# A change to a kernel

A Trainium2 kernel in Tile for eight cores. Each change is traced through the code before it is run; then its result is given, and at the end why.

## The inputs

From the reference program:

~~~python
D_MODEL = 1024
BATCH = 1
SEQ = 512
DEPTH = 2
GRID_W = 64
CTX_LEN = 256
D_MIX = D_MODEL
CONV_W = D_MIX // 4
CONV_GROUPS = 4
CONV_K = 31
GLA_W = D_MIX // 4
GLA_HEADS = 4
GLA_DV = GLA_W // GLA_HEADS
GLA_DK = GLA_DV // 2
GLA_RANK = 16
GLA_GATE_NORM = 16.0
GLA_CHUNK = 64
ATT_W = D_MIX - CONV_W - GLA_W
HEAD_DIM = 64
N_HEADS = ATT_W // HEAD_DIM
N_KV_HEADS = 2
Q_BLOCK = 128
ROPE_BASE = 10000.0
ROT_FREQS = HEAD_DIM // 4
D_FF = 2816
N_MOD = 9
EPS = 1e-6
IN_SIZES = (CONV_W, CONV_W, GLA_HEADS * GLA_DK, GLA_HEADS * GLA_DK, GLA_W, GLA_W,
            GLA_RANK, GLA_RANK, ATT_W, N_KV_HEADS * HEAD_DIM, N_KV_HEADS * HEAD_DIM)
IN_WIDTH = sum(IN_SIZES)
kernel_name = "hymba_style_conv_gla_gqa_macaron_dit"
_drawn_inputs = setup_float32
def setup_float32(seed: int = 0) -> dict:
    key = jax.random.key(0)
    ks = jax.random.split(key, 20)
    nrm = lambda k, shape, s: jax.random.normal(k, shape, jnp.float32) * s
    D = D_MODEL
    return {
        "x": nrm(ks[0], (BATCH, SEQ, D), 1.0),
        "c": nrm(ks[1], (BATCH, D), 1.0),
        "ctx": nrm(ks[2], (BATCH, CTX_LEN, D), 1.0),
        "c_ctx": nrm(ks[3], (D,), 1.0),
        "w_ada": nrm(ks[4], (DEPTH, D, N_MOD * D), 0.5 * D ** -0.5),
        "b_ada": nrm(ks[5], (DEPTH, N_MOD * D), 0.02),
        "g_norm": 1.0 + nrm(ks[6], (DEPTH, 3, D), 0.02),
        "w_ffn_in": nrm(ks[7], (DEPTH, 2, D, 2 * D_FF), D ** -0.5),
        "w_ffn_out": nrm(ks[8], (DEPTH, 2, D_FF, D), D_FF ** -0.5),
        "w_in": nrm(ks[9], (DEPTH, D, IN_WIDTH), D ** -0.5),
        "w_out": nrm(ks[10], (DEPTH, D_MIX, D), D_MIX ** -0.5),
        "w_dw": nrm(ks[11], (DEPTH, CONV_K, CONV_W), CONV_K ** -0.5),
        "b_dw": nrm(ks[12], (DEPTH, CONV_W), 0.02),
        "conv_norm_g": 1.0 + nrm(ks[13], (DEPTH, CONV_W), 0.02),
        "conv_norm_b": nrm(ks[14], (DEPTH, CONV_W), 0.02),
        "w_gla_gate": nrm(ks[15], (DEPTH, 2, GLA_RANK, GLA_HEADS * GLA_DK), GLA_RANK ** -0.5),
        "b_gla_gate": nrm(ks[16], (DEPTH, 2, GLA_HEADS * GLA_DK), 0.1),
        "gla_norm_g": 1.0 + nrm(ks[17], (DEPTH, GLA_HEADS, GLA_DV), 0.02),
        "q_norm_g": 1.0 + nrm(ks[18], (DEPTH, HEAD_DIM), 0.02),
        "k_norm_g": 1.0 + nrm(ks[19], (DEPTH, HEAD_DIM), 0.02),
    }
def setup_float32(seed=0):
    import zlib
    import numpy as np
    out = dict(_drawn_inputs(seed))
    spreads = {}
    factors = {'ctx': 2.811,
     'g_norm': 6.318,
     'b_dw': 43.465,
     'conv_norm_g': 64.0,
     'conv_norm_b': 64.0,
     'b_gla_gate': 8.0,
     'gla_norm_g': 8.0,
     'q_norm_g': 8.0,
     'k_norm_g': 8.0}
    for name, (base, spread) in spreads.items():
        noise = np.random.default_rng([zlib.crc32(name.encode()), seed]).standard_normal(out[name].shape)
        drawn = base * np.exp(spread * noise) if base else spread * noise
        out[name] = __import__('jax').numpy.asarray(drawn.astype(out[name].dtype))
    for name, factor in factors.items():
        out[name] = (out[name] * factor).astype(out[name].dtype)
    return out
def setup_inputs():
    return {k: jnp.asarray(v).astype(jnp.bfloat16) for k, v in setup_float32(0).items()}
~~~

## The kernel

This version passes the check below. Parts that the changes do not touch are left out, as marked.

~~~python
# ... lines 1 to 3 stand in the diff
BF = mybir.dt.bfloat16
HF = mybir.dt.float16
F32 = mybir.dt.float32
U8 = mybir.dt.uint8
AL = mybir.AluOpType
AF = mybir.ActivationFunctionType
X = mybir.AxisListType.X
G = [list(range(8))]
EPS = 1e-6
# ... lines 13 to 26 left out
def _consts():
    c = {}
    eye = np.eye(128, dtype=np.float32)
# ... lines 30 to 38 left out
    row, col = t // 64, t % 64
# ... lines 40 to 42 left out
    sin = np.repeat(np.sin(ang)[:, :, None, :], 2, axis=2).reshape(512, 64).T
    cos = np.concatenate([cos, cos], 0)
    sin = np.concatenate([sin, sin], 0)
    c["h"] = np.concatenate([eye, rot, cos, sin], 1).astype(np.float16)
    sel2 = np.zeros((128, 2), np.float32)
    sel2[:64, 0] = 1
    sel2[64:, 1] = 1
    bo4 = np.zeros((128, 4), np.float32)
    for q in range(4):
        bo4[32 * q : 32 * q + 32, q] = 1
# ... lines 53 to 59 stand in the diff
            if r // 2 == p // 2:
                selc[p, :, r] = 1
    c["selc"] = selc
    j = np.arange(128)[:, None]
    i = np.arange(128)[None, :]
    same = (j // 64) == (i // 64)
    m = np.stack([same & (j <= i), same & (j >= i)], 1)
    c["mask"] = m.astype(np.uint8)
    return c
class Sched:
# ... lines 70 to 77 left out
    def spawn(self, gen, prio=1, delay=0.0):
        self.n += 1
        self.gens.append([prio, self.n, self.t + delay, None, gen])
# ... lines 81 to 111 left out
class Rec:
# ... lines 113 to 115 left out
        self.ops = []
# ... lines 117 to 120 left out
    def region(self, ap):
# ... lines 122 to 124 left out
        row = self.rows[ap.tensor.name]
# ... lines 126 to 130 left out
        for st, n in reversed(dims[1:]):
            if st == 0 or n == 1:
                continue
            if st < 0:
                f0 += st * (n - 1)
                st = -st
# ... lines 137 to 147 left out
    def add(self, eng, fn, outs, ins, dur, lat, kind=None, fixed=None, dma=0.0):
# ... lines 149 to 173 left out
    def run(self, S, PO, SP, prio=None):
        ops = self.ops
# ... lines 176 to 185 left out
        order, start, fin = self.plan(prio)
        self.issue(order, S, PO, SP)
    def plan(self, prio):
        ops = self.ops
# ... lines 190 to 193 left out
        tiles = {}
# ... lines 195 to 212 left out
        free = dict.fromkeys(("PE", "DVE", "ACT", "POOL", "SP"), 0.0)
        dma = self.dma0
        cols = {}
        def pe_time(o, s_, commit=False):
# ... lines 217 to 249 left out
        order = []
        glue = None
        while avail:
# ... lines 253 to 256 left out
            for i in avail:
# ... lines 258 to 262 left out
                s_ = max(r, free[e])
                if o["kind"] == "ld" and o["fixed"] is None:
                    s_ = max(s_, dma - 1200, self.dma1, self.release.get(i, 0.0))
# ... lines 266 to 277 left out
            s_, _, i = best
# ... lines 279 to 292 left out
            gate = None
            if o["kind"] == "ld" and o["fixed"] is None and self.gates and o["w"][0][1] % 32 == 0:
                for j in reversed(order[-60:]):
# ... lines 296 to 301 left out
                    ):
                        gate = j
# ... lines 304 to 307 left out
            start[i] = s_
            if e == "PE":
                glue = o["glue"]
            if o["kind"] == "x":
                free[e] = s_ + 60
                d0 = max(dma, s_ + 330)
                dma = d0 + o["dma"]
                fin[i] = dma + 300
            elif o["kind"] == "ld":
                if o["fixed"] is not None:
# ... lines 318 to 324 stand in the diff
                    fin[i] = dma + 1000 + o["margin"]
            else:
                free[e] = s_ + (pe_time(o, s_, True) if e == "PE" else o["dur"])
                fin[i] = free[e] + o["lat"]
            for t in {r[0] for r in o["w"] + o["r"]}:
                left[t] -= 1
                if t in self.tag:
                    held[t] = max(held[t], fin[i] + 50)
                    if left[t] == 0:
                        slots[self.tag[t][0]].append(held[t])
# ... lines 335 to 340 left out
        self.order = order
        self.start, self.fin = start, fin
        return order, start, fin
    def issue(self, order, S, PO, SP):
        ops = self.ops
        for k in order:
            if isinstance(k, tuple):
                if k[0] == "tab":
                    S.preload_act_table_set("exp_and_others" if k[1] == "A" else "natural_log_exp_and_others")
                elif k[2] is not None:
                    dst, src = ops[k[1]]["ldst"], ops[k[2]]["src"]
# ... lines 352 to 355 left out
    dma0 = dma1 = 0.0
# ... lines 357 to 364 left out
class Eng:
    def __init__(self, rec, real, name):
        self.rec, self.real, self.name = rec, real, name
    def __getattr__(self, method):
        real, rec, name = self.real, self.rec, self.name
        def call(*a, **k):
            isap = lambda x: hasattr(x, "ap") and hasattr(x, "tensor")
            out = k["out"] if "out" in k else a[0]
            ins = [x for x in list(a) + [v for q, v in k.items() if q != "out"] if isap(x) and x is not out]
            inner = [x for x in ins if x.tensor.name in rec.rows]
            fn = lambda: getattr(real, method)(*a, **k)
            nfree = 1
# ... lines 377 to 381 left out
                o = rec.add("SP", fn, [out] if out.tensor.name in rec.rows else [], inner, 380, 0, "st")
                return
            if method == "matmul":
                f32 = a[1].dtype == F32
                dur, lat = max(26, nfree * 0.513) * (4 if f32 else 1), 220
            elif method == "transpose":
                dur, lat = max(26, nfree * 0.513), 220
            elif name == "ACT":
                nf = nfree
                dur, lat = 95 + nf * 0.833, 200
                f = a[2] if len(a) > 2 else k.get("func")
                if method == "activation":
                    kind = "ln" if f == AF.Ln else "tanh" if f == AF.Tanh else None
            elif name == "POOL":
                lat = 150
                if k.get("op") == AL.pow:
                    dur = 380 + 150 * nfree
# ... lines 399 to 405 stand in the diff
                if method == "tensor_reduce":
                    nf = 1
                    for st, m in list(k["in_"].ap)[1:]:
                        nf *= m
                    dur = 65 + nf / 0.96
                elif method == "memset":
                    dur = 40 + nfree * 0.3
                elif method == "tensor_tensor" and not ps_in and b2(out) and all(map(b2, inner)):
# ... lines 414 to 419 stand in the diff
                    dur = 65 + nfree / 0.96
                if out.dtype == U8:
                    kind = "u8"
            o = rec.add(name, fn, [out], inner, dur, lat, kind)
            if name == "PE":
                o["cols"] = nfree * (4 if method == "matmul" and f32 else 1)
                o["krows"] = inner[-1].ap[0][1]
                o["glue"] = None if k.get("stop", True) else o["i"] + 1
            o["src"] = out
        return call
def kernel(tc, ins, outs):
    nc = tc.nc
    rec = Rec(nc, None)
    rec.rows, rec.psum, rec.tag = {}, set(), {}
    V, S, PE, PO = (
        Eng(rec, e, q) for e, q in ((nc.vector, "DVE"), (nc.scalar, "ACT"), (nc.tensor, "PE"), (nc.gpsimd, "POOL"))
    )
    SP = nc.sync
    SPR = Eng(rec, SP, "SP")
    out = outs[0]
    cst = _consts()
    pid = SP.partition_id()
    head = SP.snap(pid // 2)
    kvh = SP.snap(pid // 4)
    sch = Sched()
# ... lines 445 to 449 left out
    ):
# ... lines 451 to 461 left out
        def pt(shape, dt, name):
            return known(P.tile(shape, dt, name=name, tag=name), shape)
        def wt(shape, dt, name, bufs=2):
            return known(W.tile(shape, dt, name=name, tag=name, bufs=bufs), shape, name, bufs)
# ... lines 466 to 472 left out
            return ps_([128, 2, 256], F32, "yy", 2)
        def psm(dt=F32):
# ... lines 475 to 484 stand in the diff
        margin = [0.0]
        def load(o, s, eng=None, fixed=None, cost=None):
            if cost is None:
                rows = 1
                for st, m in list(o.ap)[:-1]:
                    rows *= m
                run = o.ap[-1][1] * (1 if o.ap[-1][0] == 1 else 0)
                nb = max(run, 1) * (4 if o.dtype == F32 else 1 if o.dtype == U8 else 2)
# ... lines 493 to 503 left out
        def go(lst, eng=None, fixed=False):
            for o, s in lst:
                load(o, s, eng, fixed)
        def alloc_ada(i):
            for h in range(2):
                t = wl([128, 8, len(JS[h]), 128], BF, f"wada{h}")
                for q, jj in enumerate(JS[h]):
                    wada[i, jj] = (t, q)
        def load_ada_ap(i, jj):
            t, q = wada[i, jj]
            return (
                t[:, :, q, :],
                ins["w_ada"][i].rearrange("(k p) c -> p k c", p=128)[:, :, bass.ds(pid * 128 + jj * 1024, 128)],
            )
        def load_ada(i, jj):
# ... lines 519 to 533 stand in the diff
            src = ins["w_ffn_in"][i, k].rearrange("(k p) c -> p k c", p=128)
            return [
                (t[:, :, 352 * u : 352 * u + 352], src[:, :, bass.ds(pid * 352 + 2816 * u, 352)]) for u in range(2)
            ]
        def load_w2(i, k):
            t = w2[i, k] = wl([128, 3, 1024], BF, "w2", 2)
            src = ins["w_ffn_out"][i, k]
            return [
                (t[:, 0:2, :], src[0:256].rearrange("(b p) c -> p b c", p=128)),
                (t[0:96, 2, :], src[256:352]),
            ]
        def load_wi(i):
            t = wi[i] = wl([128, 8, 480], BF, "wi")
            src = ins["w_in"][i].rearrange("(k p) c -> p k c", p=128)
            lst = []
# ... lines 549 to 556 stand in the diff
        def load_wo(i):
            t = wo[i] = wl([128, 8, 128], BF, "wo")
            src = ins["w_out"][i]
            return [
                (t[0:32], src[0:256].rearrange("(r p) c -> p r c", p=32)),
                (t[32:64], src[256:512].rearrange("(r p) c -> p r c", p=32)),
                (t[64:128], src[512:1024].rearrange("(r p) c -> p r c", p=64)),
# ... lines 564 to 570 left out
        def pop(gate_tile, limit=2200):
            cost, gated = 0, False
            while LQ and cost < limit:
                c_, fn, need, key = LQ[0]
                if need and need not in sch.evt:
                    return
                LQ.pop(0)
                lst = fn()
                if lst:
                    go(lst)
                cost += c_
                if key:
# ... lines 583 to 591 stand in the diff
        bo64 = bcon[:, 296:424]
# ... lines 593 to 600 stand in the diff
        identh, roth = hcon[:, 0:128], hcon[:, 128:256]
        cosT, sinT = hcon[:, 256:768], hcon[:, 768:1280]
        selc = pt([128, 8], F32, "selc")
        mask = pt([128, 2, 128], U8, "mask")
        gqkb = pt([128, 2], BF, "gqkb")
        prm = pt([32, 8], BF, "prm")
        wgt = pt([128, 2, 64], BF, "wgt")
        bgb = pt([64, 2], BF, "bgb")
        wdw = pt([32, 2, 31], BF, "wdw")
        wpad = pt([128, 2, 36], BF, "wpad")
# ... lines 611 to 617 stand in the diff
            PO.memset(wpad[:], 0.0)
            lst = [
                (hcon[:], nc.inline_tensor(cst["h"], name="cst_h")[:, :]),
                (gqkb[0:64], ins["q_norm_g"].rearrange("i d -> d i")),
                (gqkb[64:128], ins["k_norm_g"].rearrange("i d -> d i")),
            ]
            for i in range(2):
                for d in range(2):
                    lst.append((
                        wgt[96 + 16 * d : 112 + 16 * d, i, 32 * d : 32 * d + 32],
                        ins["w_gla_gate"][i, d][:, bass.ds(head * 32, 32)],
                    ))
            for d in range(2):
                lst.append((
                    bgb[32 * d : 32 * d + 32, :],
                    ins["b_gla_gate"][:, d].rearrange("i c -> c i")[bass.ds(head * 32, 32), :],
                ))
# ... lines 635 to 640 stand in the diff
                (prm[:, 4:6], ins["conv_norm_b"].rearrange("i c -> c i")),
                (prm[:, 6:8], ins["gla_norm_g"].rearrange("i h v -> (h v) i")[bass.ds(pid * 32, 32), :]),
                (selc[:], nc.inline_tensor(cst["selc"], name="cst_s")[bass.ds(pid, 1)].rearrange("a p f -> p (a f)")),
            ]
            return lst
        def prep():
            V.memset(rmask[:], 1.0)
# ... lines 648 to 654 stand in the diff
                    V.tensor_copy(wpad[32 * s : 32 * s + 32, i, 4 - s : 35 - s], wdw[:, i, :])
                yield (0, 300, 1000)
                V.tensor_tensor(
                    out=cw[i][:].rearrange("p b (q c) -> p (b q) c", c=32),
                    in0=id32.unsqueeze(1).to_broadcast([128, 36, 32]),
                    in1=wpad[:, i, :].unsqueeze(2).to_broadcast([128, 36, 32]),
                    op=AL.mult,
                )
                yield (0, 1300, 2000)
            pp = psm()
            PE.matmul(pp[:, 0:8], rep32, prm[:], start=True, stop=True)
            V.tensor_copy(prmf[:, 0:2], pp[:, 0:2])
            V.tensor_scalar(out=prmf[:, 2:8], in0=pp[:, 2:8], scalar1=0.5, scalar2=None, op0=AL.mult)
            sch.signal("prep")
# ... lines 669 to 685 stand in the diff
                t, q = wada[i, jj]
                for k in range(8):
                    PE.matmul(pa[:, 4 * jj : 4 * jj + 4], t[:, k, q, :], sc4[:, k, :], start=k == 0, stop=k == 7)
            m, g, gt = mod[i], gsc[i], gate[i]
            a, b = min(js), max(js) + 1
            pv = pa[:, 0:36].rearrange("p (j c) -> p j c", c=4)
# ... lines 692 to 710 stand in the diff
        yr = {c: pt([128, 8, 256], HF, f"yr{c}") for c in range(3)}
        sts = {c: pt([128, 2], F32, f"sts{c}") for c in range(3)}
# ... lines 713 to 720 left out
        vaug = pt([128, 6, 64], HF, "vaug")
        onesh = pt([128, 1], HF, "onesh")
        V.memset(onesh[:], 1.0)
# ... lines 724 to 731 stand in the diff
        hph = {n: pt([128, n // 4 + 8], HF, f"hph{n}") for n in (256, 512)}
        rph = {n: pt([128, n // 4], F32, f"rph{n}") for n in (256, 512)}
        def zeros():
            yield (0, 0, 0)
            PO.memset(kaug[64:65, :], 1.0)
            yield (0, 0, 2000)
# ... lines 738 to 751 stand in the diff
            engines={ET.PE, ET.DVE, ET.Activation, ET.Pool, ET.SP}
        ):
            sems = list(cc.sems)
            def bcast(dst, src, **kw):
                s = sems.pop()
                def fn():
                    inc = cc.remote_dma_broadcast_einops(dst, src, remote_sem=s, **kw)
                    cc.wait_inc(s, inc, acquire=[dst])
                big = dst.free_size() if callable(getattr(dst, "free_size", None)) else 0
                rec.add("POOL", fn, [dst], [src], 60, 1800 if big > 200 else 500, "x", dma=1456 if big > 200 else 25)
            def hilo_b(src, n, w, rep):
                hl = wt([128, 2, 384], BF, "hlb")
# ... lines 764 to 768 left out
            def prenorm(c, i, j):
                st = 1 if c == 0 else 0
                sq = wt([128, 256], BF, "sq")
# ... lines 772 to 785 left out
                hl = wt([128, 2, 2], BF, "hl")
# ... lines 787 to 825 left out
            def ffn(c, i, k):
                st = 1 if c == 0 else 0
# ... lines 828 to 846 left out
            def ffn_out(c, i, k, a, uid):
                st = 1 if c == 0 else 0
# ... lines 849 to 863 left out
                sch.spawn(ffn_res(c, i, k), prio=1, delay=3000)
            def ffn_res(c, i, k):
                st = 1 if c == 0 else 0
                yield f"gate{i}{0 if k == 0 else 2}"
                t1 = wt([128, 4, 256], HF, "t1")
                t2 = wt([128, 2, 256], HF, "t2")
                t3 = wt([128, 256], F32, "t3")
                V.tensor_tensor(out=t1[:], in0=yr[c][:, 0:4], in1=yr[c][:, 4:8], op=AL.add)
                V.tensor_tensor(out=t2[:], in0=t1[:, 0:2], in1=t1[:, 2:4], op=AL.add)
# ... lines 873 to 879 stand in the diff
            def vgate(c, i, A, full):
                vT = wt([128, 256], HF, "vT")
                S.copy(vT[:], A[:, 0, :])
                yield (0, 0, 600)
                tp = psm(HF)
                for t in range(2):
                    PE.transpose(tp[:, 128 * t : 128 * t + 128], vT[:, 128 * t : 128 * t + 128], identh)
                pz = psm()
# ... lines 888 to 960 stand in the diff
                        dp[0:64, 64 * t : 64 * t + 64], kt_[:, 64 * t : 64 * t + 64],
# ... lines 962 to 981 stand in the diff
                col = slice(256 * c, 256 * c + 256)
                qg = wt([128, 256], HF, "qg")
                sq = wt([128, 256], BF, "sq")
                S.activation(sq[:], A[:, 1, :], AF.Square)
                S.activation(qg[:], A[:, 1, :], AF.Identity, scale=gqk[:, i : i + 1])
                yield (0, 0, 1000)
                ps = psm()
                for t in range(2):
                    PE.matmul(ps[:, 2 * t : 2 * t + 2], sq[:, 128 * t : 128 * t + 128], sel2, start=True, stop=True)
# ... lines 991 to 995 left out
                if c:
                    t3 = wt([128, 256], F32, "qt3")
# ... lines 998 to 1001 left out
                else:
                    t3 = qg
                yield (250, 450, 1200)
                hl = wt([128, 2, 4], BF, "hl4")
# ... lines 1006 to 1041 left out
            def win(c, i):
                full = not (c == 0 and i == 1)
# ... lines 1044 to 1067 left out
            def states(c0, i):
                so = wt([64, 32, 12], F32, "so", bufs=1)
                if c0 == 0:
# ... lines 1071 to 1074 left out
                    V.tensor_tensor_scan(
                        out=sv, data0=d0[:].rearrange("p v s -> p (v s)"), data1=d1[:].rearrange("p v s -> p (v s)"),
                        initial=0.0, op0=AL.mult, op1=AL.add,
# ... lines 1078 to 1081 left out
                else:
                    V.tensor_tensor_scan(
                        out=so[:].rearrange("p v s -> p (v s)"), data0=decb[:].rearrange("p v s -> p (v s)"),
                        data1=dsb[:].rearrange("p v s -> p (v s)"), initial=0.0, op0=AL.mult, op1=AL.add,
# ... lines 1086 to 1089 left out
            def att(c, i):
# ... lines 1091 to 1132 left out
                rb = psm()
                for q in range(2):
                    for k in range(nk):
                        PE.matmul(
                            rb[:, 256 + q : 257 + q], pT[:, k, 128 * q : 128 * q + 128], onesh[:], start=k == 0, stop=k == nk - 1
# ... lines 1138 to 1157 stand in the diff
                V.tensor_tensor(out=mixs[n][64:128, lo : lo + 256], in0=os_[64:128], in1=rb[64:128, 0:256], op=AL.mult)
                yield (0, 350, 0)
                sch.signal(f"att{c}{i}")
            def cg(n, i):
                chunks = (0,) if n == 256 else (1, 2)
                U = n // 4
# ... lines 1164 to 1168 left out
                pc = psm()
                for b in range(9):
                    PE.matmul(pc[:, 0:U], cw[i][:, b, :], hph[n][:, b : b + U], start=b == 0, stop=b == 8)
                yf = wt([128, 128], F32, "yf")
                yb = wt([128, 3, 128], BF, "yb")
                yield (600, 0, 100)
# ... lines 1175 to 1182 stand in the diff
                    states(1, i)
                    yield (0, 1800, 100)
                else:
                    states(0, i)
                    yield (0, 1000, 100)
                pg = psm()
# ... lines 1189 to 1195 stand in the diff
                            pg[0:32, o + 64 * q : o + 64 * q + 64], sst[:, ch, :], qe[:, 64 * ch : 64 * ch + 64],
                            start=False, stop=q == 1,
                        )
                yield (len(tiles) * 250, 0, 100)
                of = wt([128, 128], F32, "of")
                for s in range(4):
                    S.copy(of[32 * s : 32 * s + 32, 0:U], pg[0:32, 0:n].rearrange("p (u s) -> p s u", s=4)[:, 3 - s])
                S.activation(yb[:, 2, 0:U], of[:, 0:U], AF.Square)
# ... lines 1204 to 1224 left out
                hl = hilo_b(bc[0:U], U, 12, 32)
# ... lines 1226 to 1257 left out
            def wout(c, i):
                n = 256 if c == 0 else 512
                lo = 0 if c == 0 else 256 * (c - 1)
                st = 1 if c == 0 else 0
# ... lines 1262 to 1266 left out
                yield f"gate{i}1"
                py = psy()[:].rearrange("p a b -> p (a b)")
                for r in range(8):
                    PE.matmul(py[:, 0:256], wo[i][:, r, :], mixT[c][:, r, :], start=r == 0, stop=r == 7)
                V.scalar_tensor_tensor(
                    out=xr[c][:], in0=py[:, 0:256], scalar=gate[i][:, 1, st : st + 1], in1=xr[c][:], op0=AL.mult, op1=AL.add
                )
                yield (1050, 350, 100)
# ... lines 1275 to 1282 stand in the diff
                fs = hs[c][:].bitcast(BF).rearrange("p (t c) -> p t c", t=2)
                V.tensor_copy(fs, tp[:, 0:256].rearrange("p (t c) -> p t c", t=2))
                fr = hT[c][:].bitcast(BF).rearrange("p r f -> p (r f)").rearrange("p (t r c) -> p t r c", t=2, r=8)
                bcast(fr, fs, repeat="R p t c -> S p t R c")
# ... lines 1287 to 1290 left out
            def stream(c):
                tp = psm(BF)
# ... lines 1293 to 1296 left out
                for i in range(2):
                    for j in range(3):
# ... lines 1299 to 1301 left out
                        if j == 1:
                            yield f"wi{i}"
                            sch.spawn(win(c, i), prio=3)
# ... lines 1305 to 1315 stand in the diff
                            yield f"w{i}{j // 2}"
                            sch.spawn(ffn(c, i, 0 if j == 0 else 1), prio=3)
                            yield f"ffn{c}{i}{0 if j == 0 else 1}"
# ... lines 1319 to 1364 left out
            sch.spawn(ada_gen(0, (0, 1), ["mod00"], 4000), prio=0)
            for c in range(3):
# ... lines 1367 to 1373 stand in the diff
                if not isinstance(k, tuple):
                    o = rec.ops[k]; print("OP", o["eng"], int(rec.start[k]), int(rec.fin[k]), int(o["dur"]), o["kind"], (o["w"] or o["r"])[0][0], k)
~~~

## The check

Each version is built for the chip and then run in the instruction-level simulator with its race detector on. The run must end, and the outputs must be finite and agree with the reference within bounds. A version can fail by a data race, a semaphore race, a deadlock, NaN or inf, wrong values, a read of memory that it has not written, or a refusal by the build. The simulator fills memory that was never written with NaN and refuses most reads of bytes that still belong to an earlier tile. Tile gives a tile its slot at its first write; tiles of one tag take their slots in the order in which the code first writes them, while other ready work may be reordered; a deadlock over slots is found when the kernel is built.

## Change 1, to the kernel above

~~~diff
--- before.py
+++ after.py
@@ -1,3 +1,5 @@
+import math
+import ml_dtypes
 import numpy as np
 import concourse.bass as bass
 from concourse import mybir
@@ -53,7 +55,7 @@
     id32 = np.tile(np.eye(32, dtype=np.float32), (4, 1))
     rep = np.zeros((128, 128), np.float32)
     rep[:32] = id32.T
-    c["f"] = np.concatenate([eye, sel2, bo4, np.ones((128, 2), np.float32), id32, rep, np.kron(np.eye(2), np.ones((64, 64)))], 1).astype(np.float32)
+    c["f"] = np.concatenate([eye, sel2, bo4, np.ones((128, 2), np.float32), id32, rep, np.kron(np.eye(2), np.ones((64, 64)))], 1).astype(ml_dtypes.bfloat16)
     selc = np.zeros((8, 128, 8), np.float32)
     for p in range(8):
         for r in range(8):
@@ -318,7 +320,7 @@
                     fin[i] = o["fixed"]
                 else:
                     if gate is not None:
-                        free["POOL"] = max(free["POOL"], s_) + 110
+                        free["POOL"] = max(free["POOL"], s_) + 190
                     free[e] = s_ + 380
                     d0 = max(dma, s_ + 1200)
                     dma = d0 + o["dma"]
@@ -399,7 +401,7 @@
                 elif method == "memset":
                     dur = 60 + nfree * 0.35
                 else:
-                    dur = 100 + nfree * 1.8
+                    dur = 115 + nfree * 2.0
             else:
                 lat = 200
                 b2 = lambda x: x.dtype in (BF, HF)
@@ -414,6 +416,8 @@
                     dur = 65 + nfree / 1.92
                 elif method in ("tensor_copy", "tensor_scalar") and not ps_in:
                     dur = 65 + nfree / (1.92 if method == "tensor_copy" else 1.3)
+                elif method == "tensor_tensor_scan":
+                    dur = 65 + nfree * 2.02
                 elif method == "reciprocal":
                     dur = 65 + nfree * 6.5
                 else:
@@ -475,10 +479,8 @@
             return ps_([128, 512 if dt == F32 else 1024], dt, "mm", 4)
         nc.scalar.preload_act_table_set("exp_and_others")
         xin = pt([128, 6, 128], BF, "xin")
-        fcon = pt([128, 128 + 2 + 4 + 2 + 32 + 128 + 128], F32, "fcon")
-        csb = pt([128, 8, 2], BF, "csb")
-        bada = pt([128, 2, 9], BF, "bada")
-        gnb = pt([128, 6], BF, "gnb")
+        bcon = pt([128, 128 + 2 + 4 + 2 + 32 + 128 + 128], BF, "bcon")
+        prow = pt([40, 128], BF, "prow")
         wada = {}
         JS = ((0, 1, 2), (3, 4, 5, 6, 7, 8))
         clock = [2000.0]
@@ -519,15 +521,16 @@
             go([load_ada_ap(i, jj)])
         SA = nc.scalar
         go([(xin[:, 0:2, :], ins["ctx"][0].rearrange("(t p) c -> p t c", p=128))], SP, True)
-        go([(fcon[:], nc.inline_tensor(cst["f"], name="cst_f")[:, :])], SA, True)
+        go([(bcon[:], nc.inline_tensor(cst["f"], name="cst_f")[:, :])], SA, True)
         go([(xin[:, 2:6, :], ins["x"][0].rearrange("(t p) c -> p t c", p=128))], SP, True)
-        go([(csb[:, :, 0], ins["c"][0].rearrange("(k p) -> p k", p=128))], SA, True)
-        go([(csb[:, :, 1], ins["c_ctx"].rearrange("(k p) -> p k", p=128))], SA, True)
+        go([(prow[0:8], ins["c"][0].rearrange("(k p) -> k p", p=128))], SA, True)
+        go([(prow[8:16], ins["c_ctx"].rearrange("(k p) -> k p", p=128))], SA, True)
+        go([(prow[34:40], ins["g_norm"].rearrange("i j p -> (i j) p"))], SA, True)
+        for i in range(2):
+            src = ins["b_ada"][i].rearrange("(j c) -> j c", j=9)[:, bass.ds(pid * 128, 128)]
+            go([(prow[16 + 9 * i : 25 + 9 * i], src)], SP, True)
         alloc_ada(0)
         go([load_ada_ap(0, 1), load_ada_ap(0, 0)], SP, True)
-        bsrc = lambda i: ins["b_ada"][i].rearrange("(j c) -> c j", j=9)[bass.ds(pid * 128, 128), :]
-        go([(bada[:, 0, :], bsrc(0))], SP, True)
-        go([(gnb[:], ins["g_norm"].rearrange("i j p -> p (i j)"))], SP, True)
         w1, w2, wi, wo = {}, {}, {}, {}
         def load_w1(i, k):
             t = w1[i, k] = wl([128, 8, 704], BF, "w1", 2)
@@ -549,8 +552,8 @@
             for o, n, off in (
                 (0, 64, kvh * 64 + 1952), (64, 32, pid * 32 + 768), (96, 32, slice(1280, 1312)),
                 (128, 64, pid * 64 + 1312), (192, 64, kvh * 64 + 1824), (256, 32, pid * 32 + 256),
-                (288, 32, pid * 32 + 1024), (320, 32, pid * 32), (352, 32, head * 32 + 512),
-                (384, 32, head * 32 + 512), (416, 32, head * 32 + 640), (448, 32, head * 32 + 640),
+                (288, 32, pid * 32 + 1024), (320, 32, pid * 32), (352, 32, head * 32 + 640),
+(384, 32, head * 32 + 640), (416, 32, head * 32 + 512), (448, 32, head * 32 + 512),
             ):
                 lst.append((t[:, :, o : o + n], src[:, :, off if isinstance(off, slice) else bass.ds(off, n)]))
             return lst
@@ -583,9 +586,6 @@
                     sch.signal(key)
         go(load_w1(0, 0))
         go(load_w2(0, 0))
-        go([(bada[:, 1, :], bsrc(1))])
-        bcon = pt([128, 128 + 2 + 4 + 2 + 32 + 128 + 128], BF, "bcon")
-        V.tensor_copy(bcon[:], fcon[:])
         identb = bcon[:, 0:128]
         sel2 = bcon[:, 128:130]
         bo4 = bcon[:, 130:134]
@@ -593,8 +593,6 @@
         onesb = bcon[:, 134:135]
         id32 = bcon[:, 136:168]
         rep32 = bcon[0:32, 168:296]
-        epst = pt([128, 1], F32, "epst")
-        V.memset(epst[:], EPS)
         mhalf = pt([128, 8], F32, "mhalf")
         V.memset(mhalf[:], -0.5)
         hcon = pt([128, 1280], HF, "hcon")
@@ -611,7 +609,10 @@
         rmask = pt([64, 256], F32, "rmask")
         gqk = pt([128, 2], F32, "gqk")
         prmf = pt([128, 8], F32, "prmf")
-        bgf = pt([64, 2], F32, "bgf")
+        bgf = pt([64, 4], F32, "bgf")
+        identf = pt([128, 128], F32, "identf")
+        lnq = pt([128, 1], F32, "lnq")
+        V.memset(lnq[:], math.log(32.0**-0.5))
         cw = {i: pt([128, 9, 128], BF, f"cw{i}") for i in range(2)}
         def small_loads():
             PO.memset(wgt[:], 0.0)
@@ -635,6 +636,7 @@
             for i in range(2):
                 lst.append((wdw[:, i, :], ins["w_dw"][i].rearrange("k c -> c k")))
             lst += [
+                (identf[:], nc.inline_tensor(np.eye(128, dtype=np.float32), name="cst_i")[:, :]),
                 (mask[:], nc.inline_tensor(cst["mask"], name="cst_m")[:, :, :]),
                 (prm[:, 0:2], ins["b_dw"].rearrange("i c -> c i")),
                 (prm[:, 2:4], ins["conv_norm_g"].rearrange("i c -> c i")),
@@ -648,7 +650,8 @@
             V.memset(rmask[:].rearrange("p (n c) -> p n c", c=64)[:, :, 0:1], 0.0)
             V.tensor_scalar(out=gqk[0:64], in0=gqkb[0:64], scalar1=0.125, scalar2=None, op0=AL.mult)
             V.tensor_copy(gqk[64:128], gqkb[64:128])
-            V.tensor_copy(bgf[:], bgb[:])
+            V.tensor_copy(bgf[:, 0:2], bgb[:])
+            V.tensor_scalar(out=bgf[:, 2:4], in0=bgb[:], scalar1=-1.0, scalar2=None, op0=AL.mult)
             yield (0, 400, 1000)
             for i in range(2):
                 for s in range(4):
@@ -669,17 +672,21 @@
         scf = pt([128, 8, 2], F32, "scf")
         sct = pt([128, 8, 2], F32, "sct")
         sc4 = pt([128, 8, 4], BF, "sc4")
-        gnf = pt([128, 6], F32, "gnf")
+        prow_t = pt([128, 40], F32, "prow_t")
         mod = {i: pt([128, 9, 2], F32, f"mod{i}") for i in range(2)}
         gsc = {i: pt([128, 3, 2], F32, f"gsc{i}") for i in range(2)}
         gate = {i: pt([128, 3, 2], F32, f"gate{i}") for i in range(2)}
         def ada_c():
-            V.tensor_scalar(out=scf[:], in0=csb[:], scalar1=0.5, scalar2=None, op0=AL.mult)
+            tp = psm(BF)
+            PE.transpose(tp[:, 0:40], prow[:], identb[0:40, 0:40])
+            V.tensor_copy(prow_t[:], tp[:, 0:40])
+            V.tensor_scalar(
+                out=scf[:], in0=prow_t[:, 0:16].rearrange("p (s k) -> p k s", s=2), scalar1=0.5, scalar2=None, op0=AL.mult
+            )
             S.activation(sct[:], scf[:], AF.Tanh)
             V.scalar_tensor_tensor(out=scf[:], in0=sct[:], scalar=1.0, in1=scf[:], op0=AL.add, op1=AL.mult)
             V.tensor_copy(sc4[:, :, 0:2], scf[:])
             V.tensor_tensor(out=sc4[:, :, 2:4], in0=scf[:], in1=sc4[:, :, 0:2], op=AL.subtract)
-            V.tensor_copy(gnf[:], gnb[:])
         def ada(i, js):
             pa = psm()
             for jj in js:
@@ -692,19 +699,20 @@
             V.tensor_copy(m[:, a:b], pv[:, a:b, 0:2])
             V.tensor_tensor(out=m[:, a:b], in0=m[:, a:b], in1=pv[:, a:b, 2:4], op=AL.add)
             V.tensor_tensor(
-                out=m[:, a:b], in0=m[:, a:b], in1=bada[:, i, a:b].unsqueeze(2).to_broadcast([128, b - a, 2]), op=AL.add
+                out=m[:, a:b], in0=m[:, a:b], in1=prow_t[:, 16 + 9 * i + a : 16 + 9 * i + b].unsqueeze(2).to_broadcast([128, b - a, 2]), op=AL.add
             )
             for jj in js:
                 j = jj // 3
                 if jj % 3 == 1:
                     V.tensor_scalar(
-                        out=g[:, j, :], in0=m[:, jj, :], scalar1=1.0, scalar2=gnf[:, 3 * i + j : 3 * i + j + 1],
+                        out=g[:, j, :], in0=m[:, jj, :], scalar1=1.0, scalar2=prow_t[:, 34 + 3 * i + j : 35 + 3 * i + j],
                         op0=AL.add, op1=AL.mult,
                     )
                 elif jj % 3 == 2:
                     V.tensor_scalar(
                         out=gt[:, j, :], in0=m[:, jj, :], scalar1=1.0 if j == 1 else 32.0, scalar2=None, op0=AL.mult
                     )
+        xbf = {c: pt([128, 256], BF, f"xbf{c}") for c in (1, 2)}
         xr = {c: pt([128, 256], F32, f"xr{c}") for c in range(3)}
         hT = {c: pt([128, 8, 256], HF, f"hT{c}") for c in range(3)}
         hs = {c: pt([128, 256], HF, f"hs{c}") for c in range(3)}
@@ -724,8 +732,8 @@
         vtok2 = pt([128, 6, 2, 32], HF, "vtok2")
         vgl = pt([128, 6, 32], HF, "vgl")
         qe = pt([64, 768], BF, "qe")
-        ke2 = pt([64, 2, 768], BF, "ke2")
-        at = {t: pt([128, 2, 128], BF, f"at{t}") for t in range(6)}
+        ke = pt([64, 768], BF, "ke")
+        at = pt([128, 6, 2, 128], BF, "at")
         dsb = pt([64, 32, 12], F32, "dsb")
         decb = pt([64, 32, 12], F32, "decb")
         sst = pt([64, 12, 32], BF, "sst")
@@ -738,14 +746,12 @@
             PO.memset(vtok2[:], 0.0)
             PO.memset(sst[:], 0.0)
             yield (0, 0, 2000)
-            PO.memset(ke2[:], 0.0)
-            yield (0, 0, 3000)
             PO.memset(decb[:], 0.0)
             for n in (256, 512):
                 PO.memset(hph[n][:], 0.0)
             yield (0, 0, 3000)
             for t in range(6):
-                PO.memset(at[t][:], 0.0)
+                PO.memset(at[:, t], 0.0)
                 yield (0, 0, 500)
         shared = [t[:] for d in (hT, yr, strv, mrv, mixT) for t in d.values()]
         with tc.collective(replica_groups=G, shared_outs=shared, sems=68) as cc, tc.manual_schedule(
@@ -873,7 +879,7 @@
                 V.tensor_tensor(out=t3[:], in0=t2[:, 0], in1=t2[:, 1], op=AL.add)
                 j = 0 if k == 0 else 2
                 V.scalar_tensor_tensor(
-                    out=xr[c][:], in0=t3[:], scalar=gate[i][:, j, st : st + 1], in1=xr[c][:], op0=AL.mult, op1=AL.add
+                    out=(xbf if (i, k) == (1, 1) else xr)[c][:], in0=t3[:], scalar=gate[i][:, j, st : st + 1], in1=xr[c][:], op0=AL.mult, op1=AL.add
                 )
                 yield (0, 1500, 100)
                 sch.signal(f"ffn{c}{i}{k}")
@@ -888,73 +894,65 @@
                 PE.matmul(pz[0:64, 0:256], wgt[96:128, i, :], vT[96:128, :], start=True, stop=True)
                 T = slice(2 * c, 2 * c + 2)
                 t3 = tp[:, 0:256].rearrange("p (t f) -> p t f", t=2)
-                V.tensor_copy(vaug[:, T, :], t3[:, :, 0:64])
-                V.tensor_copy(vgl[:, T, :], t3[:, :, 64:96])
+                S.copy(vaug[:, T, :], t3[:, :, 0:64])
+                S.copy(vgl[:, T, :], t3[:, :, 64:96])
                 V.tensor_copy(vtok2[0:64, T, 0, :], t3[0:64, :, 64:96])
                 V.tensor_copy(vtok2[64:128, T, 1, :], t3[64:128, :, 64:96])
                 za = wt([64, 256], F32, "za")
                 la = wt([64, 256], F32, "la")
-                pass
                 S.activation(za[:], pz[0:64, 0:256], AF.Abs, bias=bgf[:, i : i + 1])
                 S.activation(za[:], za[:], AF.Exp, scale=-1.0)
+                S.activation(la[:], pz[0:64, 0:256], AF.Relu, scale=-1.0, bias=bgf[:, 2 + i : 3 + i])
                 S.activation(za[:], za[:], AF.Ln, bias=1.0)
-                V.tensor_scalar(out=la[:], in0=pz[0:64, 0:256], scalar1=bgf[:, i : i + 1], scalar2=0.0, op0=AL.add, op1=AL.min)
-                yield (300, 850, 1900)
+                yield (300, 250, 2200)
                 sch.signal(f"v{c}{i}")
-                V.tensor_tensor(out=la[:], in0=la[:], in1=za[:], op=AL.subtract)
+                V.tensor_tensor(out=la[:], in0=la[:], in1=za[:], op=AL.add)
                 cs = wt([64, 256], F32, "cs")
-                V.tensor_tensor_scan(out=cs[:], data0=rmask[:], data1=la[:], initial=0.0, op0=AL.mult, op1=AL.add)
+                V.tensor_tensor_scan(
+                    out=cs[0:32], data0=rmask[0:32], data1=la[0:32], initial=0.0, op0=AL.mult, op1=AL.add
+                )
+                V.tensor_tensor_scan(
+                    out=cs[32:64, ::-1], data0=rmask[32:64], data1=la[32:64, ::-1], initial=0.0, op0=AL.mult, op1=AL.add
+                )
                 c3 = cs[:].rearrange("p (n t) -> p n t", t=64)
                 dcs = wt([64, 4], F32, "dcs")
-                S.activation(dcs[:], c3[:, :, 63], AF.Exp, scale=1.0 / 16)
-                tot = wt([64, 4], F32, "tot")
-                V.tensor_copy(tot[:], c3[:, :, 63])
-                V.tensor_tensor(out=cs[32:64], in0=la[32:64], in1=cs[32:64], op=AL.subtract)
-                V.tensor_tensor(
-                    out=c3[32:64], in0=c3[32:64], in1=tot[32:64].unsqueeze(2).to_broadcast([32, 4, 64]), op=AL.add
-                )
-                ep = wt([64, 256], F32, "ep")
-                em = wt([128, 256], F32, "em")
-                S.activation(em[64:128], cs[:], AF.Exp, scale=-1.0 / 16)
+                S.activation(dcs[0:32], c3[0:32, :, 63], AF.Exp, scale=-1.0 / 16)
+                S.activation(dcs[32:64], c3[32:64, :, 0], AF.Exp, scale=-1.0 / 16)
+                ep = wt([128, 256], F32, "ep")
+                em = wt([64, 256], F32, "em")
+                S.activation(em[:], cs[:], AF.Exp, scale=1.0 / 16)
                 if full:
-                    S.activation(ep[:], cs[:], AF.Exp, scale=1.0 / 16)
+                    S.activation(ep[64:128], cs[:], AF.Exp, scale=-1.0 / 16, bias=lnq[64:128])
                 n0 = 4 * c
-                V.tensor_copy(
+                PO.tensor_copy(
                     decb[0:32, :, n0 : n0 + 4] if c else decb[0:32, :, 1:4],
                     (dcs[0:32, :] if c else dcs[0:32, 1:4]).unsqueeze(1).to_broadcast([32, 32, 4 if c else 3]),
                 )
                 hi = 3 if c == 0 else 15 - n0
                 nq = 3 if c == 0 else 4
-                V.tensor_copy(
+                PO.tensor_copy(
                     decb[32:64, :, hi - nq + 1 : hi + 1][:, :, ::-1], dcs[32:64, 0:nq].unsqueeze(1).to_broadcast([32, 32, nq])
                 )
-                pop(ep if full else em[64:128])
-                yield (0, 2200, 300)
+                pop(em)
+                yield (0, 1500, 500)
                 sch.signal(f"g{c}{i}")
                 yield f"gk{c}{i}"
                 col = slice(256 * c, 256 * c + 256)
                 gk = gks[c]
                 kd = wt([64, 256], BF, "kd")
-                for d in range(2):
-                    r = slice(32 * d, 32 * d + 32)
-                    V.tensor_tensor(
-                        out=ke2[r, d, col], in0=gk[64 + 32 * d : 96 + 32 * d], in1=em[64 + 32 * d : 96 + 32 * d], op=AL.mult
-                    )
-                    V.tensor_tensor(
-                        out=kd[r].rearrange("p (n t) -> p n t", t=64),
-                        in0=ke2[r, d, col].rearrange("p (n t) -> p n t", t=64),
-                        in1=dcs[r].unsqueeze(2).to_broadcast([32, 4, 64]), op=AL.mult,
-                    )
+                V.tensor_tensor(out=ke[:, col], in0=gk[0:64], in1=em[:], op=AL.mult)
+                V.tensor_tensor(
+                    out=kd[:].rearrange("p (n t) -> p n t", t=64), in0=ke[:, col].rearrange("p (n t) -> p n t", t=64),
+                    in1=dcs[:].unsqueeze(2).to_broadcast([64, 4, 64]), op=AL.mult,
+                )
                 if full:
-                    V.scalar_tensor_tensor(
-                        out=qe[:, col], in0=gk[0:64], scalar=32.0**-0.5, in1=ep[:], op0=AL.mult, op1=AL.mult
-                    )
+                    V.tensor_tensor(out=qe[:, col], in0=gk[64:128], in1=ep[64:128], op=AL.mult)
                 tp = psm(BF)
                 for t in range(2):
                     PE.transpose(tp[:, 64 * t : 64 * t + 64], kd[:, 128 * t : 128 * t + 128], identb[0:64, 0:64])
                 kt_ = wt([128, 128], BF, "kt")
                 S.copy(kt_[:], tp[:, 0:128])
-                yield (150, 1300, 300)
+                yield (150, 1000, 300)
                 dp = psm()
                 for t in range(2):
                     PE.matmul(
@@ -962,20 +960,22 @@
                         vtok2[:, 2 * c + t].rearrange("p a v -> p (a v)"), start=True, stop=True,
                     )
                 if full:
-                    pas = []
+                    pa = psm()
                     for t in range(2):
                         tk = slice(256 * c + 128 * t, 256 * c + 128 * t + 128)
-                        pa = psm()
-                        pas.append(pa)
                         for d in range(2):
-                            PE.matmul(pa[:, 128 * d : 128 * d + 128], ke2[:, d, tk], qe[:, tk], start=True, stop=True)
+                            r = slice(32 * d, 32 * d + 32)
+                            o = 256 * t + 128 * d
+                            PE.matmul(pa[:, o : o + 128], ke[r, tk], qe[r, tk], start=True, stop=True)
                 dv = dp[0:64, 0:128].rearrange("p (n v) -> p v n", v=32)
-                V.tensor_copy(dsb[0:32, :, n0 : n0 + 4], dv[0:32])
-                V.tensor_copy(dsb[32:64, :, hi - 3 : hi + 1][:, :, ::-1], dv[32:64])
+                S.copy(dsb[0:32, :, n0 : n0 + 4], dv[0:32])
+                S.copy(dsb[32:64, :, hi - 3 : hi + 1][:, :, ::-1], dv[32:64])
                 if full:
-                    for t in range(2):
-                        V.copy_predicated(at[2 * c + t][:], mask[:], pas[t][:, 0:256].rearrange("p (d i) -> p d i", d=2))
-                yield (400, 1300, 0)
+                    V.copy_predicated(
+                        at[:, 2 * c : 2 * c + 2], mask[:].unsqueeze(1).to_broadcast([128, 2, 2, 128]),
+                        pa[:].rearrange("p (t d i) -> p t d i", t=2, d=2),
+                    )
+                yield (400, 700, 0)
                 sch.signal(f"s{c}{i}")
             def qkrope(c, i, A, full):
                 lo = 0 if c == 0 else 256 * (c - 1)
@@ -1138,20 +1138,16 @@
                         )
                 rc = wt([128, 2], F32, "rc")
                 V.reciprocal(rc[:], rb[:, 256:258])
-                hl = wt([128, 2, 2], BF, "hl")
-                V.tensor_copy(hl[:, 0], rc[:])
-                V.tensor_tensor(out=hl[:, 1], in0=rc[:], in1=hl[:, 0], op=AL.subtract)
-                yield (300, 250, 0)
+                yield (300, 100, 0)
                 po = psm()
                 for k in range(nk):
                     PE.matmul(po[64:128, 0:256], vaug[:, k, :], pT[:, k, :], start=k == 0, stop=k == nk - 1)
                 yield (135 * nk, 0, 0)
                 for t in range(2):
-                    for q in range(2):
-                        PE.matmul(
-                            rb[64:128, 128 * t : 128 * t + 128], hl[:, q, t : t + 1].to_broadcast([128, 64]), identb,
-                            start=q == 0, stop=q == 1,
-                        )
+                    PE.matmul(
+                        rb[64:128, 128 * t : 128 * t + 128], rc[:, t : t + 1].to_broadcast([128, 64]), identf[:],
+                        start=True, stop=True,
+                    )
                 os_ = wt([128, 256], F32, "os")
                 S.copy(os_[64:128], po[64:128, 0:256])
                 yield (300, 0, 300)
@@ -1175,8 +1171,8 @@
                 S.activation(yf[:, 0:U], pc[:, 0:U], AF.Identity, scale=0.5, bias=prmf[:, i : i + 1])
                 S.activation(yb[:, 1, 0:U], yf[:, 0:U], AF.Square)
                 yield (0, 0, 800)
-                V.tensor_copy(yb[:, 0, 0:U], yf[:, 0:U])
-                yield (0, 100, 0)
+                S.copy(yb[:, 0, 0:U], yf[:, 0:U])
+                yield (0, 0, 0)
                 for c in chunks:
                     yield f"s{c}{i}"
                 if n != 256:
@@ -1189,7 +1185,7 @@
                 for T in tiles:
                     o = 128 * (T - tiles[0])
                     for d in range(2):
-                        PE.matmul(pg[0:32, o : o + 128], vgl[:, T, :], at[T][:, d, :], start=d == 0, stop=False)
+                        PE.matmul(pg[0:32, o : o + 128], vgl[:, T, :], at[:, T, d, :], start=d == 0, stop=False)
                     for q in range(2):
                         ch = 2 * T + q
                         PE.matmul(
@@ -1275,8 +1271,7 @@
                 done(f"woall{i}", 3 if i == 0 else 2)
                 sch.signal(f"wod{c}{i}")
             def final(c):
-                xb = wt([128, 256], BF, "sq")
-                V.tensor_copy(xb[:], xr[c][:])
+                xb = xbf[c]
                 tp = psm(BF)
                 for t in range(2):
                     PE.transpose(tp[:, 128 * t : 128 * t + 128], xb[:, 128 * t : 128 * t + 128], identb)
@@ -1305,11 +1300,11 @@
                             yield f"win{c}{i}"
                             if c == 0 and i == 1:
                                 return
-                            sch.spawn(att(c, i), prio=1)
+                            sch.spawn(att(c, i), prio=2)
                             if c == 0:
-                                sch.spawn(cg(256, i), prio=1)
+                                sch.spawn(cg(256, i), prio=0)
                             elif c == 1:
-                                sch.spawn(cg(512, i), prio=1)
+                                sch.spawn(cg(512, i), prio=0)
                             sch.spawn(wout(c, i), prio=1)
                             yield f"wod{c}{i}"
                         else:
@@ -1367,7 +1362,7 @@
                 sch.spawn(stream(c), prio=1, delay=2500)
             sch.spawn(zeros(), prio=1, delay=12000)
             sch.run()
-            rec.dma0, rec.dma1 = clock[0], 5500.0
+            rec.dma0, rec.dma1 = clock[0], 6300.0
             rec.run(nc.scalar, nc.gpsimd, SP, lambda o: o["i"])
             print("MODEL", rec.makespan)
             for k in rec.order:
~~~

### Trace

**1. The hunks, in order.**
- Imports; `c["f"]` becomes bfloat16.
- Model costs change: POOL gate 190, POOL op durations, scan cost.
- `fcon`, `csb`, `bada`, `gnb` give way to `bcon` [128,550] BF, loaded directly, and `prow` [40,128] BF with five loads.
- `wi` columns 352..479 swap the q and k sources.
- The `bcon` copy and `epst` go. `bgf` grows to [64,4]; `identf` and `lnq` are new.
- `prep` fills `bgf[:, 2:4]`. `ada_c` transposes `prow` into `prow_t`; `ada` reads `prow_t`.
- `xbf` is new. `ke2` becomes `ke` [64,768], with its memset removed; `at` becomes one tile.
- `ffn_res` and `final` use `xbf`.
- `vgate`: sign of `la`, two scans, `ep`/`em` exchange partitions, two copies go to POOL, four score matmuls go into one `pa`.
- `att`: an fp32 matmul replaces the hi/lo pair. `cg`: S.copy and new `at` indexing. Spawn priorities and `rec.dma1` change.

**2. Is every `prow` row written before the transpose?** The loads cover 0:8, 8:16, 16:25 (i=0), 25:34 (i=1) and 34:40, which is 40 rows. `PE.transpose(tp[:, 0:40], prow[:], identb[0:40, 0:40])` gives column r = row r. `scf` takes `(s k) -> p k s`: s=0 reads columns 0..7 (c), s=1 reads 8..15 (c_ctx), the layout `csb` had. For i=1, a=0, b=9 the bias slice is 25:34; for i=1, j=2 the norm column is 39. All match.

**3. Constants.** `bcon` width is 128+2+4+2+32+128+128 = 424, so `bo64 = bcon[:, 296:424]` ends exactly at the tile's end (step 1's 550 is wrong; 424 is right). The values are 0 and 1, exact in bf16. `identb` now depends on a DMA instead of a VectorE copy, and the tile is written by `go([(bcon[:], ...)])` before any reader. Whether an omitted line still names `epst` or `fcon` cannot be read here.

**4. Swapped `wi` columns: are q and k used consistently?** From `IN_SIZES`, GLA q starts at 512 and k at 640. Columns 352..415 now hold k and 416..479 hold q. If `gk` keeps the old column-to-partition mapping, `gk[0:64]` is k and `gk[64:128]` is q. The new lines `out=ke[:, col], in0=gk[0:64], in1=em[:]` and `out=qe[:, col], in0=gk[64:128], in1=ep[64:128]` agree. Each VectorE pair starts in one quadrant, 0 with 0 and 64 with 64.

**5. Gate algebra.** Before, la = min(z,0) − ln(1+e^−|z|). Now la = relu(−z) + ln(1+e^−|z|), its negative; the bias is `bgf[:, 2:4]` = −b with scale −1, so relu(−pz−b) is right. The signs flip accordingly: `em` uses +1/16, `dcs` and `ep` use −1/16. The factor 32^-0.5 moves into `lnq` as a log bias, and exp(ln a − cs/16) is the same product.

`lnq` is set on all 128 partitions. Its operand starts at 64, as the output does, while the input `cs[:]` starts at 0. The Trainium skill does not state a rule on a ScalarE bias whose start differs from the input's, so no fault can be claimed from it.

**6. Reverse scan.** `rmask` is 0 at j = 0, 64, 128, 192. With `[::-1]`, scan step j visits position 255−j, so resets fall at 255, 191, 127 and 63, the chunk ends. The result is an inclusive suffix sum, equal to the old total − prefix + la. The chunk total is therefore at `c3[32:64, :, 0]`, which `dcs[32:64]` reads. `rmask[32:64]` and `la[32:64]` share a quadrant.

**7. POOL copies.** `decb` and `dcs` are both SBUF, so POOL may access them. Partitions 0:32 and 32:64 keep their old indices. Both copies are recorded as operations with their regions, and `states` reads `decb` later. No PSUM operand reaches POOL.

**8. `at` and the predicated copy.** `at[:, 2c:2c+2]` is [128,2,2,128]; `pa` is viewed as t,d,i with offset 256t+128d+i; the mask repeats over t. For c=2, t=1 this is tile 5, the last one. `cg` reads `at[:, T, d, :]`, the same index.

**9. Score matmuls: what changes on the array?** Before, `ke2[:, d, tk]` and `qe[:, tk]` used 64 partitions from 0 for both d. The unused half was zeroed by `PO.memset(ke2[:], 0.0)`, so both directions shared one row position. Now the code has:

`PE.matmul(pa[:, o : o + 128], ke[r, tk], qe[r, tk], start=True, stop=True)` with `r = slice(32 * d, 32 * d + 32)`.

- t=0, d=0: rows 0..31, columns 0..127 of `pa`.
- t=0, d=1: rows 32..63, columns 128..255.
- t=1, d=0: rows 0..31, columns 256..383.
- t=1, d=1: rows 32..63, columns 384..511.

`pa = psm()` is 512 fp32 columns × 4 bytes = 2048 bytes, one bank. M is 128, so every matmul writes all four quadrants.

**10. Can two of them be in flight together?** The Trainium skill's TensorE page says operand start partitions choose the row tile, and that matmuls in distinct row groups run concurrently, starting about 4 ns apart. Here the row tiles are 0 and 32. The PSUM page says different row tiles may not access one bank at the same time, that software must synchronise them, and that two such writes of one tiling mode into one bank × quadrant raise the collision.

Could disjoint columns rescue it? No, the rule is by bank × quadrant.

Could program order? Matmuls complete in order, but that does not stop their output streams from overlapping. Tile gives two TensorE instructions queue order only, which is not enough across row tiles.

Is there a wait between d=0 and d=1? Nothing in the loop supplies one: the inputs `ke` and `qe` are ready for both, and `stop=True` leaves no glue. The four are issued from one loop with equal readiness, and nothing printed forces a separation for all of them over every c and i.

**11. Start flags in `pa`.** Each matmul has `start=True` and clears the bank's bits, but nothing accumulates, so overwriting is right. The values alone would be correct; the trouble is concurrent bank access.

**12. Remaining places.** In `att`, `rc` (F32) broadcast times `identf` (F32) uses 128 rows and writes `rb[64:128, 0:256]`; one row position, no accumulation. `identf` is loaded in `small_loads`. `xbf[c]` is written by `ffn_res` at (i,k)=(1,1); stream 0 returns at i=1, so only c=1,2 occur, the keys `xbf` has. `S.copy` of `vaug`, `vgl`, `dsb` and `yb` changes engine only. `bgf[:, 2:4]` is written in `prep` beside the old columns. Priorities alter order, with no printed cycle.

**13. Weighing.** The algebra, layouts and first writes close. The standing finding is step 10: removing the zero-padded `ke2` turns each direction into its own 32-row tile while both share one `pa` bank, with no ordering beyond the queue. That first arises in the first full `vgate`. The remaining uncertainty is how the simulator treats row-tile overlap and what separates the matmuls in the planned order. The forecast is a PSUM bank conflict.

Verdict before the run: it fails with a data race (chance of passing: 24 in 100).

### Result

The version failed with a data race.

~~~text
concourse.bass_interp.WorkerRaceCondition: Worker process crashed during simulation: 1 (exit code 1), 2 (exit code 1), 3 (exit code 1), 4 (exit code 1), 5 (exit code 1), 6 (exit code 1), 7 (exit code 1), 8 (exit code 1)
Worker 1 raised bass_rust.PsumBankConflict: PSUM bank conflict (core 0): PE WRITE(mm_334) and the earlier PE WRITE(mm_334) both use PSUM bank 1, partitions 0-31, and nothing orders them: the earlier instruction is PE instruction #830 and engine PE is only synchronized with PE instructions through #784. PSUM collision: two Tensor Engine matmuls from different row tiles (stationary operands at SBUF partitions 0 and 32, tiling mode 32x128) write the same PSUM bank quadrant (partitions 0-127 and 0-127) without ordering. The PE array runs different row tiles of one tiling mode concurrently; on trn2 [cut]
Prior Instruction I-1543 :  PE Matmult wait:S[DVE_88]>=139 out=[dt.float32@mm_334_set:[[512, 128], [1, 128]]] in=[dt.bfloat16@qe_191_set:[[768, 32], [1, 128]], dt.bfloat16@ke_192_set:[[768, 32], [1, 128]]] start_tensor_calc=True stop_tensor_calc=True tile_size=(32, 128) tile_position=(0, 0) ldweights=False  layer=timed_kernel
Current Instruction I-1544 :  PE Matmult out=[dt.float32@mm_334_set+128:[[512, 128], [1, 128]]] in=[dt.bfloat16@qe_191_set+24576:[[768, 32], [1, 128]], dt.bfloat16@ke_192_set+24576:[[768, 32], [1, 128]]] start_tensor_calc=True stop_tensor_calc=True tile_size=(32, 128) tile_position=(32, 0) ldweights=False  layer=timed_kernel
Prior Instruction Traceback:
File "kernel.py", line 1366, in kernel
rec.run(nc.scalar, nc.gpsimd, SP, lambda o: o["i"])
File "kernel.py", line 189, in run
self.issue(order, S, PO, SP)
File "kernel.py", line 356, in issue
ops[k]["fn"]()
File "kernel.py", line 3
~~~

## Trying a fix

Steps 9 and 10 found it: I-1543 at tile position (0, 0) and I-1544 at (32, 0) both write `mm_334`, PSUM bank 1, from `ke[r, tk]`. Each direction needs its own PSUM tile, which keeps the unpadded `ke`.

~~~diff
--- before.py
+++ after.py
@@ -961,19 +961,21 @@
                     )
                 if full:
-                    pa = psm()
-                    for t in range(2):
-                        tk = slice(256 * c + 128 * t, 256 * c + 128 * t + 128)
-                        for d in range(2):
-                            r = slice(32 * d, 32 * d + 32)
-                            o = 256 * t + 128 * d
-                            PE.matmul(pa[:, o : o + 128], ke[r, tk], qe[r, tk], start=True, stop=True)
+                    pas = []
+                    for d in range(2):
+                        r = slice(32 * d, 32 * d + 32)
+                        pa = psm()
+                        pas.append(pa)
+                        for t in range(2):
+                            tk = slice(256 * c + 128 * t, 256 * c + 128 * t + 128)
+                            PE.matmul(pa[:, 128 * t : 128 * t + 128], ke[r, tk], qe[r, tk], start=True, stop=True)
                 dv = dp[0:64, 0:128].rearrange("p (n v) -> p v n", v=32)
                 S.copy(dsb[0:32, :, n0 : n0 + 4], dv[0:32])
                 S.copy(dsb[32:64, :, hi - 3 : hi + 1][:, :, ::-1], dv[32:64])
                 if full:
-                    V.copy_predicated(
-                        at[:, 2 * c : 2 * c + 2], mask[:].unsqueeze(1).to_broadcast([128, 2, 2, 128]),
-                        pa[:].rearrange("p (t d i) -> p t d i", t=2, d=2),
-                    )
+                    for d in range(2):
+                        V.copy_predicated(
+                            at[:, 2 * c : 2 * c + 2, d, :], mask[:, d, :].unsqueeze(1).to_broadcast([128, 2, 128]),
+                            pas[d][:, 0:256].rearrange("p (t i) -> p t i", t=2),
+                        )
                 yield (400, 700, 0)
                 sch.signal(f"s{c}{i}")
~~~

Each bank now receives score matmuls from one row tile only, and its next user waits for the predicated copy. The tag `mm` keeps four slots, and `dp` plus two score tiles is the count of the passing version, so no space is added. The mask and `at` slices keep every element's place. The remaining risk is a second fault behind the first, such as the POOL copies into `decb` or the fp32 matmul in `att`; the patch itself looks sound. Chance of passing: 77 in 100.

The patched version passed the check.

The pass confirms that one PSUM tile per direction satisfies the check, and it was not run on a chip. The patch cures the fault: the two row tiles no longer share a bank, and no wait is added between them, so they may still overlap. It gives up the single `pa` bank and the single `V.copy_predicated` for both directions; `ke` stays unpadded. The printed lines show no other place to mend.

## Why change 1 failed

The deciding rule, in the message and on the Trainium skill's PSUM page, is that different row tiles of one tiling mode must not write one bank quadrant unordered. The old kernel was protected because `ke2[:, d, tk]` spanned 64 partitions from 0 for both directions: one row tile, for which queue order suffices. A chip would be harmed too: the PSUM page measures error 1004 at four or more fp32 columns per matmul, and these write 128.

The trace in hindsight. Steps 9 and 10 decided it, and they hold. In step 9 the shared row position came from the 64-partition slice; the zeroed half kept the products right.

Step 1 is false at "`bcon` [128,550] BF": 128+2+4+2+32+128+128 = 424, as step 3 corrected.

Step 3 left `epst` and `fcon` to omitted lines, and step 5 left the `lnq` start open. The patched version keeps the removals and the `lnq` operand, so the check accepts them. Step 13's doubt about the simulator's treatment of row tiles is settled by the message.

To carry over. When a change makes matmul operands start at different row-tile partitions, check that no two matmuls from different row tiles of one tiling mode write the same quadrant of one PSUM bank without a wait or an explicit drain between them. Disjoint columns and queue order do not suffice.
